# A change to a kernel

A Trainium2 kernel in Tile for eight cores. Each change is traced through the code before it is run; then its result is given, and at the end why.

## The inputs

From the reference program:

~~~python
D_MODEL = 1024
BATCH = 1
SEQ = 2048
DEPTH = 2
N_MIXERS = 3
BLOCK = 128
NORM_EPS = 1e-6
SB_HEADS = 16
SB_HEAD_DIM = 64
SB_WIDTH = SB_HEADS * SB_HEAD_DIM
MLA_HEADS = 8
MLA_NOPE_DIM = 128
MLA_ROPE_DIM = 64
MLA_QK_DIM = MLA_NOPE_DIM + MLA_ROPE_DIM
MLA_V_DIM = 128
MLA_Q_RANK = 256
MLA_KV_RANK = 128
MLA_WIDTH = MLA_HEADS * MLA_V_DIM
ROPE_THETA = 10000.0
SWA_HEADS = 16
SWA_KV_HEADS = 4
SWA_GROUP = SWA_HEADS // SWA_KV_HEADS
SWA_HEAD_DIM = 64
SWA_WINDOW = 128
SWA_WIDTH = SWA_HEADS * SWA_HEAD_DIM
kernel_name = 'hybrid_sb_mla_swa_gated_trunk'
_drawn_inputs = setup_float32
def setup_float32(seed: int = 0) -> dict:
    key = jax.random.key(0)
    ks = jax.random.split(key, 24)
    sb_in = 4 * SB_WIDTH
    mla_in = MLA_Q_RANK + MLA_KV_RANK + MLA_ROPE_DIM + MLA_WIDTH
    swa_in = SWA_WIDTH + 2 * SWA_KV_HEADS * SWA_HEAD_DIM + SWA_WIDTH
    return {
        'x': jax.random.normal(ks[0], (BATCH, SEQ, D_MODEL), jnp.float32),
        'l0_norm': _gain(ks[1], D_MODEL),
        'l0_w_in': _dense(ks[2], D_MODEL, sb_in),
        'l0_w_out': _dense(ks[3], SB_WIDTH, D_MODEL),
        'l1_norm': _gain(ks[4], D_MODEL),
        'l1_w_in': _dense(ks[5], D_MODEL, mla_in),
        'l1_q_a_norm': _gain(ks[6], MLA_Q_RANK),
        'l1_w_uq': _dense(ks[7], MLA_Q_RANK, MLA_HEADS * MLA_QK_DIM),
        'l1_kv_a_norm': _gain(ks[8], MLA_KV_RANK),
        'l1_w_ukv': _dense(ks[9], MLA_KV_RANK, MLA_HEADS * (MLA_NOPE_DIM + MLA_V_DIM)),
        'l1_q_head_norm': _gain(ks[10], MLA_QK_DIM),
        'l1_k_head_norm': _gain(ks[11], MLA_QK_DIM),
        'l1_w_out': _dense(ks[12], MLA_WIDTH, D_MODEL),
        'l2_norm': _gain(ks[13], D_MODEL),
        'l2_w_in': _dense(ks[14], D_MODEL, swa_in),
        'l2_q_head_norm': _gain(ks[15], SWA_HEAD_DIM),
        'l2_k_head_norm': _gain(ks[16], SWA_HEAD_DIM),
        'l2_sinks': 0.5 * jax.random.normal(ks[17], (SWA_HEADS,), jnp.float32),
        'l2_w_out': _dense(ks[18], SWA_WIDTH, D_MODEL),
        'l3_norm': _gain(ks[19], D_MODEL),
        'l3_w_in': _dense(ks[20], D_MODEL, sb_in),
        'l3_w_out': _dense(ks[21], SB_WIDTH, D_MODEL),
    }
def setup_float32(seed=0):
    import zlib
    import numpy as np
    out = dict(_drawn_inputs(seed))
    spreads = {}
    factors = {'l0_norm': 4.636,
     'l1_norm': 8.0,
     'l1_q_a_norm': 8.0,
     'l1_kv_a_norm': 8.0,
     'l1_q_head_norm': 8.0,
     'l1_k_head_norm': 8.0}
    for name, (base, spread) in spreads.items():
        noise = np.random.default_rng([zlib.crc32(name.encode()), seed]).standard_normal(out[name].shape)
        drawn = base * np.exp(spread * noise) if base else spread * noise
        out[name] = __import__('jax').numpy.asarray(drawn.astype(out[name].dtype))
    for name, factor in factors.items():
        out[name] = (out[name] * factor).astype(out[name].dtype)
    return out
def setup_inputs():
    return {k: jnp.asarray(v).astype(jnp.bfloat16) for k, v in setup_float32(0).items()}
~~~

## The kernel

This version passes the check below. Parts that the changes do not touch are left out, as marked.

~~~python
import math
import numpy as np
import ml_dtypes
import concourse.bass as bass
from concourse import mybir
AF = mybir.ActivationFunctionType
OP = mybir.AluOpType
AX = mybir.AxisListType
BF = mybir.dt.bfloat16
F16 = mybir.dt.float16
F32 = mybir.dt.float32
I32 = mybir.dt.int32
GROUPS = [list(range(8))]
S = 2048
D = 1024
EPS = 1e-6
CORES = ("core_a", "core_b", "hbm")
def input_shard_spec():
    return {
        "l1_w_uq": (None, CORES),
        "l1_w_ukv": (None, CORES),
    }
class _Off:
    def __init__(self, t, lo):
        self.t, self.lo = t, lo
    def __getitem__(self, idx):
        a, b, c = idx
        return self.t[a, b, c.start - self.lo:c.stop - self.lo]
def _consts():
    ident = np.eye(128, dtype=np.float32)
    i = np.arange(128)
    tri = np.where(i[:, None] > i[None, :], -1.0, 0.0).astype(np.float32)
    neg8 = np.full((128, 128), -1.0, np.float32)
    ones = np.ones((128, 128), np.float32)
    sel = np.zeros((128, 128), np.float32)
    sel[:64] = 1.0
    fold = np.tile(np.eye(64, dtype=np.float32), (2, 2))
    c = np.concatenate([ident, tri, neg8, ones, sel, fold], axis=1)
    half = 32
    inv = (10000.0 ** (-np.arange(half, dtype=np.float32) / half)).astype(np.float32)
    ang = inv[:, None] * np.arange(S, dtype=np.float32)[None, :]
    cos, sin = np.cos(ang), np.sin(ang)
    cs = np.concatenate([cos, cos, -sin, sin], axis=0).astype(np.float32)
    causal = np.where(i[None, :] <= i[:, None], 0.0, -1.0e9).astype(np.float32)
    dif = np.eye(128, dtype=np.float32) - np.eye(128, k=-1, dtype=np.float32)
    nxt = np.zeros((128, 128), np.float32)
    nxt[0, 127] = -1.0
    return np.concatenate([c, causal, dif, nxt], axis=1).astype(ml_dtypes.bfloat16), cs
class _Fill:
    def __init__(self):
        self.gens = []
    def add(self, *gens):
        self.gens.extend(gens)
    def step(self, n=1):
        while n and self.gens:
            try:
                next(self.gens[0])
                n -= 1
            except StopIteration:
                self.gens.pop(0)
    def drain(self):
        self.step(10 ** 9)
def take(g, n):
    for _ in range(n):
        next(g, None)
        yield
def _space(n):
    for _ in range(n):
        yield
def kernel(tc, ins, outs):
# ... lines 71 to 78 left out
    with tc.sbuf_pool(name="cst", bufs=1) as cst, \
# ... lines 80 to 82 left out
         tc.sbuf_pool(name="lp", bufs=13) as lp, \
         tc.psum_pool(name="pz", bufs=2) as pz, \
         tc.psum_pool(name="pm", bufs=2) as pm, \
         tc.psum_pool(name="po", bufs=2) as po, \
         tc.manual_schedule():
        warm = cst.tile([128, 2], F32, name="warm")
# ... lines 89 to 91 left out
        for a in range(2):
            t = act.tile([128, D], BF, name=f"xn{a}")
            for b in range(2):
                nc.sync.dma_start(out=t[b * 64:(b + 1) * 64, :], in_=x[0, bass.ds(pid * 64 + (2 * a + b) * 512, 64), :])
            xn.append(t)
        g0 = cst.tile([128, 8], BF, name="g0")
        nc.sync.dma_start(g0[:], ins["l0_norm"][:].rearrange("(k p) -> p k", p=128))
        cb = cst.tile([128, 9 * 128], BF, name="cb")
        nc.sync.dma_start(cb[:], c_dram[:, :])
        ident, tri, ones, sel, fold = (cb[:, 0:128], cb[:, 128:256], cb[:, 384:512], cb[:, 512:640], cb[:, 640:768])
        causal = cb[:, 768:896]
        dif = cb[:, 896:1024]
        nxt = cb[:, 1024:1152]
        w0 = wp.tile([128, 8, 512], BF, name="w0", tag="w0")
        def load_w0(js):
            for j in js:
                nc.sync.dma_start(
                    out=w0[:, :, j * 128:(j + 1) * 128],
                    in_=ins["l0_w_in"][:, bass.ds(pid * 128 + j * 1024, 128)].rearrange("(k p) f -> p k f", p=128))
        load_w0((0,))
        identf = cst.tile([128, 128], F32, name="identf")
        rmask = cst.tile([128, 8, 16], F32, name="rmask")
        nc.gpsimd.memset(rmask[:], 1.0)
        nc.gpsimd.memset(rmask[:, :, 0:1], 0.0)
        c64 = cst.tile([128, 1], F16, name="c64")
        nc.vector.memset(c64[:], 0.5)
        onesf = cst.tile([128, 128], F32, name="onesf")
        nc.gpsimd.memset(onesf[:], 1.0)
        def rstd(dst, ssq, dim, shape, extra=1.0):
            xs = wk.tile(shape, F32, name=f"nx{len(cnt)}", tag=f"nx{shape[1]}", bufs=1)
            t = wk.tile(shape, F32, name=f"nt{len(cnt)}", tag=f"nt{shape[1]}", bufs=1)
            cnt.append(0)
            nc.vector.tensor_scalar(xs[:], ssq, 1.0 / dim, EPS, OP.mult, OP.add)
            nc.vector.tensor_scalar(dst.bitcast(I32), xs[:].bitcast(I32), -0.5, 1597463007.0, OP.mult, OP.add)
            for it in range(2):
                nc.vector.scalar_tensor_tensor(t[:], dst, -0.5, dst, OP.mult, OP.mult)
# ... lines 128 to 130 left out
        xh = [lp.tile([128, 8, 128], F16, name=f"xh{a}", tag="L") for a in range(2)]
        x01 = wp.tile([128, 2, 8, 8, 64], F16, name="x01", tag="x01")
        x23 = wp.tile([128, 2, 8, 8, 64], F16, name="x23", tag="x23")
        xc = [x01[:, 0], x01[:, 1], x23[:, 0], x23[:, 1]]
        def gather_x(c):
            with tc.collective(replica_groups=GROUPS, shared_outs=[xc[c]], sems=1) as cc:
                (r,) = cc.sems
                inc = cc.remote_dma_broadcast_einops(xc[c], xh[c // 2][:, :, (c % 2) * 64:(c % 2) * 64 + 64], remote_sem=r, repeat="R p k t -> S p R k t")
                cc.wait_inc(r, inc, acquire=[xc[c]])
        s0 = wk.tile([128, 2], F32, name="s0", tag="s0", bufs=1)
        r0 = wk.tile([128, 2], F32, name="r0", tag="r0", bufs=1)
        for a in range(2):
            junk = lp.tile([128, D], BF, name=f"junk{a}", tag="L")
            nc.scalar.activation(junk[:], xn[a][:], AF.Square, accum_out=s0[:, a:a + 1])
        for a in range(2):
            rstd(r0[:, a:a + 1], s0[:, a:a + 1], D, [128, 1])
            dh = wk.tile([128, 128], F16, name=f"dh{a}", tag="dg", bufs=6)
            dl = wk.tile([128, 128], F16, name=f"dl{a}", tag="dg", bufs=6)
# ... lines 149 to 151 left out
            for q in range(2):
                pp = pm.tile([128, 4, 128], F32, name=f"xt{a}{q}", tag="mm")
# ... lines 154 to 164 left out
        qT = act.tile([128, S], F16, name="qT")
        kT = act.tile([128, S], F16, name="kT")
        sg = act.tile([128, S], F16, name="sg")
        v = act.tile([128, 16, 128], F16, name="v")
        dv = act.tile([128, 20, 128], F16, name="dv")
        v0n = act.tile([128, 128], F16, name="v0n")
        v0b = act.tile([128, 128], F32, name="v0b")
        og = act.tile([128, S], F16, name="og")
        nc.vector.memset(v0n[:], 0.0)
        mode = ["B", 0]
        def ps_tile(shape, name):
            if mode[0] == "A":
                mode[1] += 1
                if mode[1] % 3 == 0:
                    return po.tile(shape, F32, name=name, tag="o")
            return pm.tile(shape, F32, name=name, tag="mm")
        def proj0(c):
            cs = slice(c * 512, (c + 1) * 512)
            xT = xc[c]
            for n, (j, dst) in enumerate(((0, qT), (1, kT), (3, sg))):
                pp = ps_tile([128, 512], f"pj{c}{j}")
                for k in range(8):
                    nc.tensor.matmul(pp[:], w0[:, k, j * 128:(j + 1) * 128], xT[:, :, k, :], start=(k == 0), stop=(k == 7))
                    if k == 3:
                        yield
                nc.vector.tensor_copy(dst[:, cs], pp[:])
                yield
            pv = ps_tile([128, 4, 128], f"pv{c}")
            for t in range(4):
                for k in range(8):
                    for e in range(2):
                        nc.tensor.matmul(pv[e * 64:(e + 1) * 64, t, :], xT[:, t * 2 + e, k, :], w0[:, k, 256:384],
                                         start=(k == 0), stop=(k == 7), skip_group_check=True)
                if t == 1:
                    yield
            nc.vector.tensor_copy(v[:, c * 4:c * 4 + 4, :], pv[:])
            yield
            if c == 0:
                nc.vector.tensor_scalar(v0n[0:1, :], v[0:1, 0, :], -1.0, None, OP.mult)
                pb = pm.tile([128, 128], F32, name="pb", tag="mm")
                nc.tensor.matmul(pb[:], ones, v0n[:], start=True, stop=True)
                nc.vector.tensor_copy(v0b[:], pb[:])
            lo = 4 * c - 1 if c else 0
            for part in range(2 if c else 1):
                if part:
                    pd = pm.tile([128, 128], F32, name=f"pd{c}1", tag="mm")
                    blocks = [4 * c - 1]
                else:
                    pd = pm.tile([128, 4, 128], F32, name=f"pd{c}0", tag="mm")
                    blocks = range(4 * c, 4 * c + 4)
                for b in blocks:
                    dst = pd[:] if part else pd[:, b - 4 * c, :]
                    end = b == 4 * c + 3
                    nc.tensor.matmul(dst, dif, v[:, b, :], start=True, stop=end)
                    if not end:
                        nc.tensor.matmul(dst, nxt, v[:, b + 1, :], start=False, stop=True)
                if part:
                    nc.vector.tensor_copy(dv[:, c * 5 - 1, :], pd[:])
                else:
                    nc.vector.tensor_copy(dv[:, c * 5:c * 5 + 4, :], pd[:])
            yield
        L = {}
        W = {}
        A = {}
        TH = {}
        SL = {}
        OA = {}
        def phase_a(c):
            R = 4 * c + 4
            C = po.tile([128, 4, 2, 16], F32, name=f"C{c}", tag="o")
            nc.vector.memset(C[:], 0.0)
            def colsum(j):
                lt = L[c, j]
                for tb in range(max(0, j - 4 * c), 4):
                    for h in range(2):
                        nc.tensor.matmul(C[:, tb, h, R - 1 - j:R - j], lt[:, h, tb * 128:(tb + 1) * 128], ones[:, 0:1], start=True, stop=True)
            for j in range(4 * c + 3, -1, -1):
                lo = max(0, j - 4 * c) * 128
                ts = slice(c * 512 + lo, (c + 1) * 512)
                z = pz.tile([128, 2, 512], F32, name=f"za{c}_{j}", tag="z")
                for h in range(2):
                    hp = slice(h * 64, h * 64 + 64)
                    nc.tensor.matmul(z[:, h, lo:512], kT[hp, j * 128:(j + 1) * 128], qT[hp, ts], start=True, stop=True)
                if lo and c == 0:
                    lt = lp.tile([128, 2, 512], F16, name=f"L{c}_{j}", tag="L")
                elif lo:
                    lt = _Off(lp.tile([128, 2, 512 - lo], F16, name=f"L{c}_{j}", tag=f"L{lo}", bufs=1), lo)
                else:
                    lt = lp.tile([128, 2, 512], F16, name=f"L{c}_{j}", tag="L")
                nc.scalar.activation(lt[:, :, lo:512], z[:, :, lo:512], AF.Softplus, scale=0.125)
                if j >= 4 * c:
                    blk = lt[:, :, lo:lo + 128]
                    nc.gpsimd.affine_select(out=blk, in_=blk, pattern=[[0, 2], [1, 128]], compare_op=OP.is_gt, fill=0.0,
                                            base=0, channel_multiplier=-1)
                L[c, j] = lt
                if j + 2 <= 4 * c + 3:
                    colsum(j + 2)
                yield
            colsum(1)
            colsum(0)
            cum = wk.tile([128, 128], F32, name=f"cum{c}", tag="cum", bufs=2)
            nc.vector.tensor_tensor_scan(cum[:], rmask[:].rearrange("p a r -> p (a r)"), C[:].rearrange("p t h r -> p (t h r)"), 0.0,
                                         OP.mult, OP.add)
            W[c] = cum
            yield
        def phase_b(c):
            R = 4 * c + 4
            w = wk.tile([128, 4, 2, 17], F32, name=f"w{c}", tag="w", bufs=2)
            acc = wk.tile([128, 4, 2, 64], F32, name=f"acc{c}", tag="acc", bufs=2)
            ah = wk.tile([128, 4, 128], F16, name=f"ah{c}", tag="ah", bufs=2)
            A[c] = ah
            pend = []
            def setup():
                wv = w[:].rearrange("p t h r -> p (t h) r")
                nc.gpsimd.memset(wv[:, :, 0:1], 1.0)
                nc.scalar.activation(wv[:, :, 1:R + 1], W[c][:].rearrange("p (a r) -> p a r", a=8)[:, :, 0:R], AF.Exp, scale=-1.0)
                nc.vector.tensor_tensor(acc[:], v0b[:].rearrange("p (h d) -> p h d", h=2).unsqueeze(1).to_broadcast([128, 4, 2, 64]),
                                        w[:, :, :, R:R + 1].to_broadcast([128, 4, 2, 64]), OP.mult)
                nc.gpsimd.tensor_tensor(acc[:], acc[:], v[:, 4 * c:4 * c + 4, :].rearrange("p t (h d) -> p t h d", h=2), OP.add)
            def av(j, at):
                i = j - 4 * c
                lo = max(0, i)
                o = po.tile([128, 4, 2, 64], F32, name=f"o{c}_{j}", tag="o")
                jc, ji = j // 4, j % 4
                slot = jc * 5 + (3 if i == 3 else 4 if ji == 3 else ji)
                for tb in range(lo, 4):
                    for h in range(2):
                        nc.tensor.matmul(o[:, tb, h, :], at[:, h, tb * 128:(tb + 1) * 128], dv[:, slot, h * 64:(h + 1) * 64],
                                         start=True, stop=True)
                tmp = wk.tile([128, 4, 2, 64], F32, name=f"tm{c}_{j}", tag="tmp", bufs=3)
                nc.vector.tensor_tensor(tmp[:, lo:4], o[:, lo:4], w[:, lo:4, :, R - 1 - j:R - j].to_broadcast([128, 4 - lo, 2, 64]),
                                        OP.mult)
                dst = acc[:, lo:4] if j else ah[:].rearrange("p t (h d) -> p t h d", h=2)
                (nc.vector if j % 4 == 1 and c >= 2 else nc.gpsimd).tensor_tensor(dst, acc[:, lo:4], tmp[:, lo:4], OP.add)
            for j in range(4 * c + 3, -1, -1):
                i = j - 4 * c
                lo = max(0, i) * 128
                z = pz.tile([128, 2, 512], F32, name=f"zb{c}_{j}", tag="z")
                lt = L.pop((c, j))
                for h in range(2):
                    nc.tensor.matmul(z[:, h, lo:512], tri, lt[:, h, lo:512], start=True, stop=True)
                at = wk.tile([128, 2, 512], F16, name=f"at{c}_{j}", tag="at", bufs=3)
                nc.scalar.activation(at[:, :, lo:512], z[:, :, lo:512], AF.Exp)
                if i >= 0:
                    blk = at[:, :, lo:lo + 128]
                    nc.gpsimd.affine_select(out=blk, in_=blk, pattern=[[0, 2], [1, 128]], compare_op=OP.is_gt, fill=0.0,
                                            base=0, channel_multiplier=-1)
                if j == 4 * c + 2:
                    setup()
                pend.append((j, at))
                if len(pend) > 2:
                    av(*pend.pop(0))
                yield
            av(*pend.pop(0))
            th = wk.tile([128, 512], F16, name=f"th{c}", tag="th")
            nc.scalar.activation(th[:], sg[:, c * 512:(c + 1) * 512], AF.Tanh, scale=0.5)
            TH[c] = th
            yield
            av(*pend.pop(0))
        def finish_b(c):
            cs = slice(c * 512, (c + 1) * 512)
            sl = wk.tile([128, 512], F16, name=f"sl{c}", tag="sl")
            SL[c] = sl
            nc.vector.scalar_tensor_tensor(sl[:], TH[c][:], 1.0, sg[:, cs], OP.add, OP.mult)
            yield
        def finish_c(c):
            cs = slice(c * 512, (c + 1) * 512)
            sl = SL[c]
            ah = A[c]
            ot = pm.tile([128, 4, 128], F32, name=f"ot{c}", tag="mm")
            for t in range(4):
                nc.tensor.matmul(ot[:, t, :], ah[:, t, :], ident, start=True, stop=True)
            nc.vector.scalar_tensor_tensor(og[:, cs], ot[:].rearrange("p t f -> p (t f)"), 0.5, sl[:], OP.mult, OP.mult)
            OA[c] = exchange(f"oa{c}", og[:, cs].rearrange("p (s f) -> p s f", s=8), rearrange="R p S f -> S p R f",
                             shape=[128, 8, 64], bufs=2)
            yield
        def exchange(name, src, dt=F16, rearrange=None, repeat=None, shape=None, dst=None, tag=None, bufs=1):
            if dst is None:
                dst = wp.tile(shape, dt, name=name, tag=tag or "x" + name[:2], bufs=bufs)[:]
            with tc.collective(replica_groups=GROUPS, shared_outs=[dst], sems=1) as cc:
                (r,) = cc.sems
                inc = cc.remote_dma_broadcast_einops(dst, src, remote_sem=r, rearrange=rearrange, repeat=repeat)
                cc.wait_inc(r, inc, acquire=[dst])
            return dst
        wq = wp.tile([128, 2, 256], BF, name="wq")
        wkv = wp.tile([128, 256], BF, name="wkv")
        w1 = wp.tile([128, 8, 1536], BF, name="w1", tag="w1")
        wo0 = wp.tile([128, 8, D], BF, name="wo0", tag="wo")
        csk = cst.tile([128, 4, 64], F32, name="csk")
        gqa = cst.tile([128, 2], BF, name="gqa")
        gkva = cst.tile([128, 1], BF, name="gkva")
        g1 = cst.tile([128, 8], BF, name="g1")
        gn = cst.tile([128, 1], F32, name="gn")
        K = {}
        def hold(dst, srct):
            nc.gpsimd.tensor_copy(dst, srct)
        def load_small():
            uq = ins["l1_w_uq"][:, :].rearrange("(k p) f -> p k f", p=128)
            nc.sync.dma_start(out=wq[:, :, 0:192], in_=uq)
            nc.sync.dma_start(out=wq[:, :, 192:224], in_=uq[:, :, 160:192])
            nc.sync.dma_start(out=wq[:, :, 224:256], in_=uq[:, :, 128:160])
            nc.sync.dma_start(out=wkv[:], in_=ins["l1_w_ukv"][:, :])
            nc.sync.dma_start(gqa[:], ins["l1_q_a_norm"][:].rearrange("(k p) -> p k", p=128))
            nc.sync.dma_start(gkva[:], ins["l1_kv_a_norm"][:].rearrange("(k p) -> p k", p=128))
            nc.sync.dma_start(g1[:], ins["l1_norm"][:].rearrange("(k p) -> p k", p=128))
            nc.sync.dma_start(identf[:], id_dram[:, :])
            for c in range(4):
                nc.sync.dma_start(csk[:, c, :], cs_dram[:, bass.ds(pid * 64 + c * 512, 64)])
            rope_parts = [(128, 192), (160, 192), (128, 160)]
            for name, src_name, parts in (("gqn", "l1_q_head_norm", [(0, 128)]), ("gkn", "l1_k_head_norm", [(0, 128)]),
                                          ("gqr", "l1_q_head_norm", rope_parts), ("gkr", "l1_k_head_norm", rope_parts)):
                t = cst.tile([128, 1], BF, name=name)
                p = 0
                for a, b in parts:
                    nc.sync.dma_start(t[p:p + b - a, :], ins[src_name][a:b].unsqueeze(1))
                    p += b - a
                K[name] = t
        def convert_small():
            for name in ("gqn", "gkn", "gqr", "gkr"):
                t32 = cst.tile([128, 1], F32, name=name + "f")
                nc.gpsimd.tensor_copy(t32[:], K[name][:])
                K[name] = t32
            nc.gpsimd.tensor_tensor(gn[:], K["gqn"][:], K["gkn"][:], OP.mult)
            nc.gpsimd.tensor_scalar(csk[:], csk[:], K["gkr"][:, 0:1], None, OP.mult)
            nc.gpsimd.tensor_tensor(gn[:], K["gqn"][:], K["gkn"][:], OP.mult)
        def load_wo(dst, name):
            for q in range(4):
                nc.sync.dma_start(out=dst[:, 2 * q:2 * q + 2, :],
                                  in_=ins[name][256 * q:256 * q + 256, :].rearrange("(k p) f -> p k f", p=128))
        def load_w1():
            wi = ins["l1_w_in"][:, :].rearrange("(k p) f -> p k f", p=128)
            nc.sync.dma_start(out=w1[:, :, 0:448], in_=wi[:, :, 0:448])
            nc.sync.dma_start(out=w1[:, :, 448:480], in_=wi[:, :, 416:448])
            nc.sync.dma_start(out=w1[:, :, 480:512], in_=wi[:, :, 384:416])
            for q in range(4):
                nc.sync.dma_start(out=w1[:, :, 512 + 256 * q:768 + 256 * q], in_=wi[:, :, 448 + 256 * q:704 + 256 * q])
        gm = og
        X = {}
        G = {}
        def late_tiles():
            nonlocal x1, vm, qn, qr, kn, kr
            t = wp.tile([128, 4096], F16, name="late", tag="w0")
            x1 = t[:, 0:2048].rearrange("p (c m t) -> p c m t", c=4, m=8)
            vm = t[:, 2048:4096].rearrange("p (b f) -> p b f", b=16)
            t = wp.tile([128, 4, 2048], F16, name="qk", tag="x23")
            qn, qr, kn, kr = (t[:, i] for i in range(4))
        x1 = vm = qn = qr = kn = kr = None
        def mla_in(c):
# ... lines 413 to 415 left out
            sq = wk.tile([128, 8, 64], BF, name=f"sq1{c}", tag="sq1", bufs=1)
            x1g = wk.tile([128, 8, 64], F16, name=f"x1g{c}", tag="x1g", bufs=2)
# ... lines 418 to 428 left out
            r1 = wk.tile([128, 64], F32, name=f"r1{c}", tag="r1", bufs=2)
            pay = wk.tile([128, 5, 64], F16, name=f"pay{c}", tag="pay", bufs=1)
            gt = wk.tile([128, 8, 64], F16, name=f"gt{c}", tag="gt", bufs=3)
# ... lines 432 to 435 left out
            yield
            ps = ps_tile([128, 64], f"ssq1{c}")
            for k in range(8):
                nc.tensor.matmul(ps[:], ones, sq[:, k, :], start=(k == 0), stop=(k == 7))
            rstd(r1[:], ps[:], D, [128, 64])
            lat = wk.tile([128, 4, 64], F32, name=f"lat{c}", tag="lat", bufs=1)
            nc.vector.tensor_tensor(lat[:], pl[:], r1[:].unsqueeze(1).to_broadcast([128, 4, 64]), OP.mult)
            sq2 = wk.tile([128, 4, 64], BF, name=f"sq2{c}", tag="sq2", bufs=1)
            nc.vector.tensor_tensor(sq2[:], lat[:], lat[:], OP.mult)
            kc = wk.tile([128, 64], F16, name=f"kc{c}", tag="kc", bufs=1)
            nc.vector.tensor_tensor(kc[:], lat[:, 3, :], csk[:, c, :], OP.mult)
            pg = ps_tile([128, 8, 64], f"pg{c}")
            def gates(ms):
                for m in ms:
                    for k in range(8):
                        nc.tensor.matmul(pg[:, m, :], w1[:, k, 512 + m * 128:512 + (m + 1) * 128], x1g[:, k, :],
                                         start=(k == 0), stop=(k == 7))
            gates(range(4))
            yield
            gates(range(4, 8))
            yield
            ps2 = ps_tile([128, 4, 64], f"ssq2{c}")
            nc.tensor.matmul(ps2[:, 0, :], ones, sq2[:, 0, :], start=True, stop=False)
            nc.tensor.matmul(ps2[:, 0, :], ones, sq2[:, 1, :], start=False, stop=True)
            nc.tensor.matmul(ps2[:, 1, :], ones, sq2[:, 2, :], start=True, stop=False)
            nc.tensor.matmul(ps2[:, 1, :], ones, sq2[:, 2, :], start=False, stop=True)
            nc.tensor.matmul(ps2[:, 2, :], sel, sq2[:, 3, :], start=True, stop=True)
            nc.tensor.matmul(ps2[:, 3, :], fold, kc[:], start=True, stop=True)
            r2 = wk.tile([128, 128], F32, name=f"r2{c}", tag="r2", bufs=1)
            rstd(r2[:], ps2[:, 0:2, :].rearrange("p a b -> p (a b)"), 256, [128, 128])
            nc.vector.tensor_scalar(pay[:, 4, :], ps2[:, 2, :], 1.0 / 64, None, OP.mult)
            nc.vector.tensor_copy(pay[:, 3, :], ps2[:, 3, :])
            for m in range(2):
                nc.vector.scalar_tensor_tensor(pay[:, m, :], lat[:, m, :], gqa[:, m:m + 1], r2[:, 0:64], OP.mult, OP.mult)
            nc.vector.scalar_tensor_tensor(pay[:, 2, :], lat[:, 2, :], gkva[:, 0:1], r2[:, 64:128], OP.mult, OP.mult)
            X[c] = exchange(f"la{c}", pay[:], repeat="R p f t -> S p R f t", shape=[128, 8, 5, 64], bufs=2)
            nc.vector.tensor_tensor(gt[:], pg[:], r1[:].unsqueeze(1).to_broadcast([128, 8, 64]), OP.mult)
            G[c] = gt
            yield
        def mla_gate(c):
            gt = G[c]
            tt = wk.tile([128, 8, 64], F16, name=f"tt{c}", tag="tt", bufs=1)
            nc.scalar.activation(tt[:], gt[:], AF.Tanh, scale=0.5)
            nc.vector.scalar_tensor_tensor(gt[:], tt[:], 1.0, gt[:], OP.add, OP.mult)
            G[c] = exchange(f"ga{c}", gt[:], rearrange="R p S f -> S p R f", shape=[128, 8, 64], bufs=4)
            yield
        sc = 1.0 / math.sqrt(192.0)
        rqc = act.tile([128, 16], F32, name="rqc")
        CSQ = {}
        def up_ps(c, shape, name):
            if c < 3:
                return ps_tile(shape, name)
            return pz.tile(shape, F32, name=name, tag="z")
        def load_csq(c):
            CSQ[c] = wk.tile([128, 512], F32, name=f"csq{c}", tag="csq", bufs=1)
            nc.sync.dma_start(CSQ[c][:], cs_dram[:, c * 512:(c + 1) * 512])
        def mla_up(c):
            la = X[c]
            tail = c == 3
            cs = slice(c * 512, (c + 1) * 512)
            csq = CSQ.pop(c)
            kv = wk.tile([128, 2, 8, 64], F16, name=f"kv{c}", tag="kv", bufs=1)
            (nc.vector if tail else nc.gpsimd).tensor_copy(kv[:, 0], la[:, :, 2, :])
            (nc.vector if tail else nc.gpsimd).tensor_copy(kv[:, 1], la[:, :, 4, :])
            kvl, pe = (kv[:, i].rearrange("p r t -> p (r t)") for i in range(2))
            pn = up_ps(c, [128, 512], f"pn{c}")
            for k in range(2):
                nc.tensor.matmul(pn[:], wq[:, k, 0:128], la[:, :, k, :], start=(k == 0), stop=(k == 1))
            s1 = wk.tile([128, 512], BF, name=f"s1{c}", tag="th")
            nc.scalar.activation(s1[:], pn[:], AF.Square)
            nc.scalar.activation(qn[:, cs], pn[:], AF.Copy, scale=gn[:, 0:1])
            pr = up_ps(c, [128, 512], f"pr{c}")
            for k in range(2):
                nc.tensor.matmul(pr[:], wq[:, k, 128:256], la[:, :, k, :], start=(k == 0), stop=(k == 1))
            s2 = wk.tile([128, 512], BF, name=f"s2{c}", tag="sl")
# ... lines 511 to 517 left out
            s3 = wk.tile([128, 512], BF, name=f"s3{c}", tag="th")
            nc.scalar.activation(s3[:], pk[:], AF.Square)
            kt = wk.tile([128, 512], F32, name=f"kt{c}", tag="tmp", bufs=3)
# ... lines 521 to 529 left out
            rr = wk.tile([128, 8], F32, name=f"rr{c}", tag="rr")
            rstd(rr[:], ps[:], 192, [128, 8])
            dgs = []
            for t in range(4):
                dgk = wk.tile([128, 128], F32, name=f"dgk{c}{t}", tag="dgk", bufs=4)
# ... lines 535 to 550 left out
        P = {}
        def attn_s(tb, u):
            n = (tb + 1) * 128
            ts = slice(tb * 128, (tb + 1) * 128)
            w = min(1024, n - u * 1024)
            if u == 0:
                P[tb] = (wk.tile([128, 2], F32, name=f"nm{tb}", tag="nm", bufs=12), wk.tile([128, 2], F32, name=f"sm{tb}", tag="sm", bufs=12), [])
            nm, sm, p = P[tb]
            if n <= 512:
                z = pm.tile([128, 512], F32, name=f"s{tb}_{u}", tag="mm")
            else:
                z = pz.tile([128, 1024], F32, name=f"s{tb}_{u}", tag="z")
            for b in range(0, w, 512):
                e = min(512, w - b)
                ks = slice(u * 1024 + b, u * 1024 + b + e)
                last = u * 1024 + b + e == n
                nc.tensor.matmul(z[:, b:b + e], qn[:, ts], kn[:, ks], start=True, stop=False)
                nc.tensor.matmul(z[:, b:b + e], qr[:, ts], kr[:, ks], start=False, stop=not last)
                if last:
                    nc.tensor.matmul(z[:, b + e - 128:b + e], ident, causal, start=False, stop=True)
            mx = wk.tile([128, 1], F32, name=f"mx{tb}{u}", tag="mx")
            nc.vector.reduce_max(mx[:], z[:, 0:w], axis=AX.X)
            nc.vector.tensor_scalar(nm[:, u:u + 1], mx[:], rqc[:, tb:tb + 1], -1.0, OP.mult, OP.mult)
            pu = lp.tile([128, 1024], F16, name=f"p{tb}_{u}", tag="L")
            p.append(pu)
            nc.scalar.activation(pu[:, 0:w], z[:, 0:w], AF.Exp, bias=nm[:, u:u + 1], scale=rqc[:, tb:tb + 1],
                                 accum_out=sm[:, u:u + 1])
        def attn_n1(tb):
            nm, sm, p = P[tb]
            dg = []
            f = nn = None
            if len(p) == 2:
                nn = wk.tile([128, 1], F32, name=f"nn{tb}", tag="nn", bufs=10)
                nc.vector.tensor_tensor(nn[:], nm[:, 0:1], nm[:, 1:2], OP.min)
                f = wk.tile([128, 2], F32, name=f"f{tb}", tag="f", bufs=10)
            P[tb] = (nm, sm, p, dg, f, nn)
        def attn_n2(tb):
            nm, sm, p, dg, f, nn = P[tb]
            if f is not None:
                nc.scalar.activation(f[:], nm[:], AF.Exp, bias=nn[:, 0:1], scale=-1.0)
        def attn_n3(tb):
            nm, sm, p, dg, f, nn = P[tb]
            dg.extend(wk.tile([128, 128], F16, name=f"dg{tb}{u}", tag="dg", bufs=6) for u in range(len(p)))
            rs = wk.tile([128, 2], F32, name=f"rs{tb}", tag="rs", bufs=4)
            if f is not None:
                nc.vector.tensor_tensor(sm[:], sm[:], f[:], OP.mult)
                nc.vector.tensor_tensor(rs[:, 0:1], sm[:, 0:1], sm[:, 1:2], OP.add)
                nc.vector.reciprocal(rs[:, 0:1], rs[:, 0:1])
                for u in range(2):
                    nc.vector.tensor_scalar(dg[u][:], ident, f[:, u:u + 1], rs[:, 0:1], OP.mult, OP.mult)
            else:
                nc.vector.reciprocal(rs[:, 0:1], sm[:, 0:1])
                nc.vector.tensor_scalar(dg[0][:], ident, rs[:, 0:1], None, OP.mult)
        O = {}
        def attn_t(tb, u):
            p, dg = P[tb][2:4]
            nb = min(8, tb + 1 - 8 * u)
            pt = lp.tile([128, 8, 128], F16, name=f"pt{tb}_{u}", tag="L")
            for b0 in range(0, nb, 4):
                b1 = min(nb, b0 + 4)
                pp = pm.tile([128, 4, 128], F32, name=f"tp{tb}_{u}{b0}", tag="mm")
                for b in range(b0, b1):
                    nc.tensor.matmul(pp[:, b - b0, :], p[u][:, b * 128:(b + 1) * 128], dg[u][:], start=True, stop=True)
                (nc.scalar.copy if b0 == 0 else nc.vector.tensor_copy)(pt[:, b0:b1, :], pp[:, 0:b1 - b0, :])
            O[tb, u] = pt
        def attn_o(tb, u):
            pt = O.pop((tb, u))
            nb = min(8, tb + 1 - 8 * u)
            if u == 0:
                O[tb] = po.tile([128, 128], F32, name=f"om{tb}", tag="o")
            o = O[tb]
            last = u == tb // 8
            for b in range(nb):
                nc.tensor.matmul(o[:], vm[:, 8 * u + b, :], pt[:, b, :], start=(u == 0 and b == 0), stop=(last and b == nb - 1))
            if last:
                ts = slice(tb * 128, (tb + 1) * 128)
                nc.vector.scalar_tensor_tensor(gm[:, ts], o[:], 0.5, G[tb // 4][:].rearrange("p r t -> p (r t)")[:, (tb % 4) * 128:(tb % 4 + 1) * 128], OP.mult, OP.mult)
        def units_of(tbs):
            return [(tb, u) for tb in tbs for u in range(tb // 8 + 1)]
        def attn_first(tbs):
            prev = None
            for tb, u in units_of(tbs):
                if prev is not None:
                    attn_n2(prev)
                    prev = None
                attn_s(tb, u)
                if u == tb // 8:
                    attn_n1(tb)
                    prev = tb
                yield
            attn_n2(prev)
        def attn_second(tbs):
            us = units_of(tbs)
            n = len(us)
            for k in range(n + 2):
                if k < n and us[k][1] == 0:
                    attn_n3(us[k][0])
                if 1 <= k <= n:
                    attn_t(*us[k - 1])
                if k >= 2:
                    attn_o(*us[k - 2])
                yield
        def attn(tbs, lag=4):
            a, b = attn_first(tbs), attn_second(tbs)
            n = len(units_of(tbs))
            for k in range(n + lag + 2):
                if k >= lag - 1:
                    next(b, None)
                if k <= n:
                    next(a, None)
                yield
        def mla_out(c):
            ob = exchange(f"ob{c}", gm[:, c * 512:(c + 1) * 512].rearrange("p (s f) -> p s f", s=8),
                          rearrange="R p S f -> S p R f", shape=[128, 8, 64], tag="xoa", bufs=2)
            yield
            if c % 2 == 0:
                YB[0] = wp.tile([128, 2, 8, 512], BF, name=f"yb{c}", tag=("wo", "w1")[c // 2])
            pp = po.tile([128, 512], F32, name=f"fo{c}", tag="o")
            for m in range(4):
                for n in range(2):
                    nc.tensor.matmul(pp[n * 64:n * 64 + 64, m * 128:(m + 1) * 128], x1[:, c, n * 4 + m, :], ident,
                                     start=(m == 0), stop=False, skip_group_check=True)
            yield
            for k in range(8):
                for n in range(2):
                    nc.tensor.matmul(pp[n * 64:n * 64 + 64, :], ob[:, k, :], wo1[:, k, n * 512:(n + 1) * 512],
                                     start=False, stop=(k == 7), skip_group_check=True)
                if k == 3:
                    yield
            y = wk.tile([128, 512], BF, name=f"y{c}", tag="ah", bufs=2)
            nc.vector.tensor_copy(y[:], pp[:])
            ya = exchange(f"ya{c}", y[:], dt=BF, repeat="R p f -> S p R f", dst=YB[0][:, c % 2])
            for n in range(2):
                nc.sync.dma_start(out=out[0, c * 512:(c + 1) * 512, n * 512:(n + 1) * 512].rearrange("(r t) f -> t r f", r=8),
                                  in_=ya[n * 64:n * 64 + 64])
            yield
        YB = [None]
        id_dram = nc.inline_tensor(np.eye(128, dtype=np.float32))
        F = _Fill()
        def main(gen, n):
            for _ in gen:
                F.step(n)
        def step(g, n=1):
            for _ in range(n):
                next(g, None)
        p0, p1, p2, p3 = (proj0(c) for c in range(4))
        step(p0, 8)
        hold(wq[0:1, 0, 0:1], x23[0:1, 1, 0, 0, 0:1])
        load_small()
        hold(wo0[0:1, :, 0:1], x23[0:1, 1, 0, 0, 0:8].unsqueeze(2))
        load_wo(wo0, "l0_w_out")
        hold(w1[0:1, 0, 0:1536:256], x23[0:1, 1, 0, 0, 0:6])
        load_w1()
        mode[0] = "A"
        F.add(p0, p1)
        main(phase_a(0), 2)
        F.drain()
        wo1 = wp.tile([128, 8, D], BF, name="wo1", tag="x01")
        load_wo(wo1, "l1_w_out")
        F.add(p2)
        main(phase_a(1), 1)
        mode[0] = "B"
        F.add(take(p3, 5))
        main(phase_b(0), 1)
        convert_small()
        F.drain()
        F.add(finish_b(0), take(p3, 1), finish_c(0))
        main(phase_b(1), 1)
        F.drain()
        mode[0] = "A"
        load_csq(0)
        step(p3, 1)
        F.add(finish_b(1), p3)
        def after_p3():
            late_tiles()
            yield
        F.add(finish_c(1), after_p3(), _space(1), mla_in(0))
        main(phase_a(2), 1)
        mode[0] = "B"
        F.add(mla_gate(0), mla_up(0), mla_in(1))
        main(phase_b(2), 1)
        F.drain()
        mode[0] = "A"
        F.add(finish_b(2), mla_up(1), finish_c(2), _space(1), mla_in(2))
        main(phase_a(3), 1)
        mode[0] = "B"
        F.add(mla_gate(1), mla_gate(2), mla_up(2), attn(range(4)))
        main(phase_b(3), 1)
        F.drain()
        mode[0] = "A"
        m3, u3, o0, o1, o2, o3 = mla_in(3), mla_up(3), mla_out(0), mla_out(1), mla_out(2), mla_out(3)
        s1, t1 = attn_first(range(4, 12)), attn_second(range(4, 12))
        step(o0)
        step(s1, 2)
        F.add(finish_b(3), finish_c(3))
        F.drain()
        step(s1, 3)
        for _ in m3:
            step(s1)
        F.add(mla_gate(3))
        F.drain()
        step(s1, 9)
        step(t1, 3)
        step(o0)
        step(t1, 1)
        step(o0)
        step(t1, 1)
        step(u3)
        step(t1, 2)
        step(o1)
        step(o0, 9)
        step(u3)
        step(t1, 2)
        step(u3)
        step(o1)
        step(t1, 1)
        step(o1)
        step(u3, 3)
        att = attn((15, 14, 13, 12))
        step(t1, 1)
        step(att, 1)
        step(t1, 1)
        step(o1, 9)
        step(att, 1)
        step(t1, 9)
        step(o2)
        step(att, 3)
        step(o2, 9)
        step(att, 99)
        step(o3, 9)
~~~

## The check

Each version is built for the chip and then run in the instruction-level simulator with its race detector on. The run must end, and the outputs must be finite and agree with the reference within bounds. A version can fail by a data race, a semaphore race, a deadlock, NaN or inf, wrong values, a read of memory that it has not written, or a refusal by the build. The simulator fills memory that was never written with NaN and refuses most reads of bytes that still belong to an earlier tile. Tile gives a tile its slot at its first write; tiles of one tag take their slots in the order in which the code first writes them, while other ready work may be reordered; a deadlock over slots is found when the kernel is built.

## Change 1, to the kernel above

~~~diff
--- before.py
+++ after.py
@@ -45,7 +45,8 @@
     dif = np.eye(128, dtype=np.float32) - np.eye(128, k=-1, dtype=np.float32)
     nxt = np.zeros((128, 128), np.float32)
     nxt[0, 127] = -1.0
-    return np.concatenate([c, causal, dif, nxt], axis=1).astype(ml_dtypes.bfloat16), cs
+    upper = np.triu(np.ones((128, 128), np.float32), 1)
+    return np.concatenate([c, causal, dif, nxt, upper], axis=1).astype(ml_dtypes.bfloat16), cs
 class _Fill:
     def __init__(self):
         self.gens = []
@@ -96,12 +97,13 @@
             xn.append(t)
         g0 = cst.tile([128, 8], BF, name="g0")
         nc.sync.dma_start(g0[:], ins["l0_norm"][:].rearrange("(k p) -> p k", p=128))
-        cb = cst.tile([128, 9 * 128], BF, name="cb")
+        cb = cst.tile([128, 10 * 128], BF, name="cb")
         nc.sync.dma_start(cb[:], c_dram[:, :])
         ident, tri, ones, sel, fold = (cb[:, 0:128], cb[:, 128:256], cb[:, 384:512], cb[:, 512:640], cb[:, 640:768])
         causal = cb[:, 768:896]
         dif = cb[:, 896:1024]
         nxt = cb[:, 1024:1152]
+        upper = cb[:, 1152:1280]
         w0 = wp.tile([128, 8, 512], BF, name="w0", tag="w0")
         def load_w0(js):
             for j in js:
@@ -307,8 +309,7 @@
                 nc.scalar.activation(at[:, :, lo:512], z[:, :, lo:512], AF.Exp)
                 if i >= 0:
                     blk = at[:, :, lo:lo + 128]
-                    nc.gpsimd.affine_select(out=blk, in_=blk, pattern=[[0, 2], [1, 128]], compare_op=OP.is_gt, fill=0.0,
-                                            base=0, channel_multiplier=-1)
+                    nc.vector.tensor_tensor(blk, blk, upper.unsqueeze(1).to_broadcast([128, 2, 128]), OP.mult)
                 if j == 4 * c + 2:
                     setup()
                 pend.append((j, at))
@@ -453,6 +454,8 @@
             gates(range(4))
             yield
             gates(range(4, 8))
+            if not tail:
+                nc.vector.tensor_tensor(gt[:], pg[:], r1[:].unsqueeze(1).to_broadcast([128, 8, 64]), OP.mult)
             yield
             ps2 = ps_tile([128, 4, 64], f"ssq2{c}")
             nc.tensor.matmul(ps2[:, 0, :], ones, sq2[:, 0, :], start=True, stop=False)
@@ -469,7 +472,8 @@
                 nc.vector.scalar_tensor_tensor(pay[:, m, :], lat[:, m, :], gqa[:, m:m + 1], r2[:, 0:64], OP.mult, OP.mult)
             nc.vector.scalar_tensor_tensor(pay[:, 2, :], lat[:, 2, :], gkva[:, 0:1], r2[:, 64:128], OP.mult, OP.mult)
             X[c] = exchange(f"la{c}", pay[:], repeat="R p f t -> S p R f t", shape=[128, 8, 5, 64], bufs=2)
-            nc.vector.tensor_tensor(gt[:], pg[:], r1[:].unsqueeze(1).to_broadcast([128, 8, 64]), OP.mult)
+            if tail:
+                nc.vector.tensor_tensor(gt[:], pg[:], r1[:].unsqueeze(1).to_broadcast([128, 8, 64]), OP.mult)
             G[c] = gt
             yield
         def mla_gate(c):
@@ -485,7 +489,7 @@
         def up_ps(c, shape, name):
             if c < 3:
                 return ps_tile(shape, name)
-            return pz.tile(shape, F32, name=name, tag="z")
+            return ps_tile(shape, name)
         def load_csq(c):
             CSQ[c] = wk.tile([128, 512], F32, name=f"csq{c}", tag="csq", bufs=1)
             nc.sync.dma_start(CSQ[c][:], cs_dram[:, c * 512:(c + 1) * 512])
@@ -568,6 +572,7 @@
                 nc.tensor.matmul(z[:, b:b + e], qr[:, ts], kr[:, ks], start=False, stop=not last)
                 if last:
                     nc.tensor.matmul(z[:, b + e - 128:b + e], ident, causal, start=False, stop=True)
+            Z[tb, u] = z
             mx = wk.tile([128, 1], F32, name=f"mx{tb}{u}", tag="mx")
             nc.vector.reduce_max(mx[:], z[:, 0:w], axis=AX.X)
             nc.vector.tensor_scalar(nm[:, u:u + 1], mx[:], rqc[:, tb:tb + 1], -1.0, OP.mult, OP.mult)
@@ -577,87 +582,88 @@
                                  accum_out=sm[:, u:u + 1])
         def attn_n1(tb):
             nm, sm, p = P[tb]
-            dg = []
             f = nn = None
             if len(p) == 2:
-                nn = wk.tile([128, 1], F32, name=f"nn{tb}", tag="nn", bufs=10)
+                nn = wk.tile([128, 1], F32, name=f"nn{tb}", tag="nn", bufs=6)
                 nc.vector.tensor_tensor(nn[:], nm[:, 0:1], nm[:, 1:2], OP.min)
-                f = wk.tile([128, 2], F32, name=f"f{tb}", tag="f", bufs=10)
-            P[tb] = (nm, sm, p, dg, f, nn)
+                f = wk.tile([128, 2], F32, name=f"f{tb}", tag="f", bufs=6)
+            P[tb] = (nm, sm, p, f, nn)
         def attn_n2(tb):
-            nm, sm, p, dg, f, nn = P[tb]
+            nm, sm, p, f, nn = P[tb]
             if f is not None:
                 nc.scalar.activation(f[:], nm[:], AF.Exp, bias=nn[:, 0:1], scale=-1.0)
-        def attn_n3(tb):
-            nm, sm, p, dg, f, nn = P[tb]
-            dg.extend(wk.tile([128, 128], F16, name=f"dg{tb}{u}", tag="dg", bufs=6) for u in range(len(p)))
-            rs = wk.tile([128, 2], F32, name=f"rs{tb}", tag="rs", bufs=4)
-            if f is not None:
-                nc.vector.tensor_tensor(sm[:], sm[:], f[:], OP.mult)
-                nc.vector.tensor_tensor(rs[:, 0:1], sm[:, 0:1], sm[:, 1:2], OP.add)
-                nc.vector.reciprocal(rs[:, 0:1], rs[:, 0:1])
-                for u in range(2):
-                    nc.vector.tensor_scalar(dg[u][:], ident, f[:, u:u + 1], rs[:, 0:1], OP.mult, OP.mult)
-            else:
-                nc.vector.reciprocal(rs[:, 0:1], sm[:, 0:1])
-                nc.vector.tensor_scalar(dg[0][:], ident, rs[:, 0:1], None, OP.mult)
+        Z = {}
         O = {}
-        def attn_t(tb, u):
-            p, dg = P[tb][2:4]
+        def attn_t(tb, u, inplace):
+            p = P[tb][2][u]
             nb = min(8, tb + 1 - 8 * u)
             pt = lp.tile([128, 8, 128], F16, name=f"pt{tb}_{u}", tag="L")
+            z = Z.pop((tb, u))
             for b0 in range(0, nb, 4):
                 b1 = min(nb, b0 + 4)
-                pp = pm.tile([128, 4, 128], F32, name=f"tp{tb}_{u}{b0}", tag="mm")
+                if inplace:
+                    pp = z[:, b0 * 128:b0 * 128 + 512].rearrange("p (a b) -> p a b", a=4)
+                else:
+                    pp = pm.tile([128, 4, 128], F32, name=f"tp{tb}_{u}{b0}", tag="mm")[:]
                 for b in range(b0, b1):
-                    nc.tensor.matmul(pp[:, b - b0, :], p[u][:, b * 128:(b + 1) * 128], dg[u][:], start=True, stop=True)
+                    nc.tensor.matmul(pp[:, b - b0, :], p[:, b * 128:(b + 1) * 128], ident, start=True, stop=True)
                 (nc.scalar.copy if b0 == 0 else nc.vector.tensor_copy)(pt[:, b0:b1, :], pp[:, 0:b1 - b0, :])
             O[tb, u] = pt
         def attn_o(tb, u):
             pt = O.pop((tb, u))
             nb = min(8, tb + 1 - 8 * u)
             if u == 0:
-                O[tb] = po.tile([128, 128], F32, name=f"om{tb}", tag="o")
-            o = O[tb]
-            last = u == tb // 8
+                O[tb] = po.tile([128, 3, 128], F32, name=f"om{tb}", tag="o")
             for b in range(nb):
-                nc.tensor.matmul(o[:], vm[:, 8 * u + b, :], pt[:, b, :], start=(u == 0 and b == 0), stop=(last and b == nb - 1))
-            if last:
-                ts = slice(tb * 128, (tb + 1) * 128)
-                nc.vector.scalar_tensor_tensor(gm[:, ts], o[:], 0.5, G[tb // 4][:].rearrange("p r t -> p (r t)")[:, (tb % 4) * 128:(tb % 4 + 1) * 128], OP.mult, OP.mult)
-        def units_of(tbs):
-            return [(tb, u) for tb in tbs for u in range(tb // 8 + 1)]
-        def attn_first(tbs):
-            prev = None
-            for tb, u in units_of(tbs):
-                if prev is not None:
-                    attn_n2(prev)
-                    prev = None
-                attn_s(tb, u)
-                if u == tb // 8:
-                    attn_n1(tb)
-                    prev = tb
-                yield
-            attn_n2(prev)
-        def attn_second(tbs):
-            us = units_of(tbs)
+                nc.tensor.matmul(O[tb][:, u, :], pt[:, b, :], vm[:, 8 * u + b, :], start=(b == 0), stop=(b == nb - 1))
+            if u < tb // 8:
+                return
+            nm, sm, p, f, nn = P[tb]
+            rs = wk.tile([128, 2], F32, name=f"rs{tb}", tag="rs", bufs=4)
+            on = wk.tile([128, 128], F16, name=f"on{tb}", tag="dg", bufs=6)
+            if u:
+                nc.vector.tensor_tensor(sm[:], sm[:], f[:], OP.mult)
+                nc.vector.tensor_tensor(rs[:, 0:1], sm[:, 0:1], sm[:, 1:2], OP.add)
+                nc.vector.reciprocal(rs[:, 0:1], rs[:, 0:1])
+                nc.vector.tensor_scalar(f[:], f[:], rs[:, 0:1], None, OP.mult)
+                o0 = wk.tile([128, 128], F32, name=f"o0{tb}", tag="o0", bufs=2)
+                nc.vector.tensor_scalar(o0[:], O[tb][:, 0, :], f[:, 0:1], None, OP.mult)
+                nc.vector.scalar_tensor_tensor(on[:], O[tb][:, 1, :], f[:, 1:2], o0[:], OP.mult, OP.add)
+            else:
+                nc.vector.reciprocal(rs[:, 0:1], sm[:, 0:1])
+                nc.vector.tensor_scalar(on[:], O[tb][:, 0, :], rs[:, 0:1], None, OP.mult)
+            P[tb] = on
+        def attn_f(tb):
+            on = P.pop(tb)
+            om = O.pop(tb)
+            nc.tensor.matmul(om[:, 2, :], on[:], ident, start=True, stop=True)
+            ts = slice(tb * 128, (tb + 1) * 128)
+            ga = G[tb // 4].rearrange("p r t -> p (r t)")[:, (tb % 4) * 128:(tb % 4 + 1) * 128]
+            nc.vector.scalar_tensor_tensor(gm[:, ts], om[:, 2, :], 0.5, ga, OP.mult, OP.mult)
+        def attn(tbs, inplace=()):
+            us = [(tb, u) for tb in tbs for u in range((tb // 8 if tb >= 0 else 0) + 1)]
             n = len(us)
-            for k in range(n + 2):
-                if k < n and us[k][1] == 0:
-                    attn_n3(us[k][0])
-                if 1 <= k <= n:
-                    attn_t(*us[k - 1])
-                if k >= 2:
-                    attn_o(*us[k - 2])
-                yield
-        def attn(tbs, lag=4):
-            a, b = attn_first(tbs), attn_second(tbs)
-            n = len(units_of(tbs))
-            for k in range(n + lag + 2):
-                if k >= lag - 1:
-                    next(b, None)
-                if k <= n:
-                    next(a, None)
+            for k in range(n + 5):
+                i = k - 1
+                if 0 <= i < n and us[i][0] >= 0 and us[i][0] in inplace:
+                    attn_t(*us[i], True)
+                i = k - 2
+                if 0 <= i < n and us[i][0] >= 0 and us[i][0] not in inplace:
+                    attn_t(*us[i], False)
+                i = k - 1
+                done = us[i][0] if 0 <= i < n and us[i][0] >= 0 and us[i][1] == us[i][0] // 8 else None
+                if done is not None:
+                    attn_n2(done)
+                if k < n and us[k][0] >= 0:
+                    attn_s(*us[k])
+                    if us[k][1] == us[k][0] // 8:
+                        attn_n1(us[k][0])
+                i = k - 4
+                if 0 <= i < n and us[i][0] >= 0 and us[i][1] == us[i][0] // 8:
+                    attn_f(us[i][0])
+                i = k - 3
+                if 0 <= i < n and us[i][0] >= 0:
+                    attn_o(*us[i])
                 yield
         def mla_out(c):
             ob = exchange(f"ob{c}", gm[:, c * 512:(c + 1) * 512].rearrange("p (s f) -> p s f", s=8),
@@ -695,24 +701,24 @@
                 next(g, None)
         p0, p1, p2, p3 = (proj0(c) for c in range(4))
         step(p0, 8)
+        mode[0] = "A"
+        F.add(p0, p1)
+        main(phase_a(0), 2)
+        F.drain()
         hold(wq[0:1, 0, 0:1], x23[0:1, 1, 0, 0, 0:1])
         load_small()
         hold(wo0[0:1, :, 0:1], x23[0:1, 1, 0, 0, 0:8].unsqueeze(2))
         load_wo(wo0, "l0_w_out")
         hold(w1[0:1, 0, 0:1536:256], x23[0:1, 1, 0, 0, 0:6])
         load_w1()
-        mode[0] = "A"
-        F.add(p0, p1)
-        main(phase_a(0), 2)
-        F.drain()
         wo1 = wp.tile([128, 8, D], BF, name="wo1", tag="x01")
         load_wo(wo1, "l1_w_out")
         F.add(p2)
         main(phase_a(1), 1)
+        convert_small()
         mode[0] = "B"
         F.add(take(p3, 5))
         main(phase_b(0), 1)
-        convert_small()
         F.drain()
         F.add(finish_b(0), take(p3, 1), finish_c(0))
         main(phase_b(1), 1)
@@ -739,42 +745,35 @@
         F.drain()
         mode[0] = "A"
         m3, u3, o0, o1, o2, o3 = mla_in(3), mla_up(3), mla_out(0), mla_out(1), mla_out(2), mla_out(3)
-        s1, t1 = attn_first(range(4, 12)), attn_second(range(4, 12))
         step(o0)
-        step(s1, 2)
+        att = attn((4, 5, 6, 7, 8, 9, 10, 11, -1, -1, -1, -1, 15, 14, 13, 12), range(4, 12))
+        step(att, 2)
         F.add(finish_b(3), finish_c(3))
         F.drain()
-        step(s1, 3)
+        step(att, 2)
         for _ in m3:
-            step(s1)
+            step(att)
         F.add(mla_gate(3))
         F.drain()
-        step(s1, 9)
-        step(t1, 3)
+        step(att)
         step(o0)
-        step(t1, 1)
         step(o0)
-        step(t1, 1)
-        step(u3)
-        step(t1, 2)
-        step(o1)
+        step(att)
         step(o0, 9)
         step(u3)
-        step(t1, 2)
+        step(att)
+        step(u3)
+        step(att)
         step(u3)
         step(o1)
-        step(t1, 1)
-        step(o1)
-        step(u3, 3)
-        att = attn((15, 14, 13, 12))
-        step(t1, 1)
-        step(att, 1)
-        step(t1, 1)
+        step(att)
+        step(o1, 2)
+        step(att)
+        step(u3, 9)
         step(o1, 9)
-        step(att, 1)
-        step(t1, 9)
+        step(att, 3)
         step(o2)
-        step(att, 3)
+        step(att, 2)
         step(o2, 9)
         step(att, 99)
         step(o3, 9)
~~~

### Trace

1. Hunks in order.
- `_consts`: adds `upper` (`np.triu(...,1)`); the constant array goes from 9 to 10 blocks of 128.
- `cb`: 1152 to 1280 columns, new view `cb[:, 1152:1280]`.
- `phase_b`: the diagonal `affine_select` on `at` becomes a VectorE multiply by `upper`.
- `mla_in`: the `gt` product moves before a yield when `not tail`.
- `up_ps`: c = 3 takes `ps_tile` (tags "mm"/"o") instead of "z".
- `attn_s` records `Z[tb, u]`; `attn_n3` goes; `attn_t` may transpose into `z`; `attn_o` makes a [q, f] result in `po` [128,3,128], normalises it to `on` (tag "dg"); `attn_f` transposes it back; `attn` is one pipeline.
- Loads move after `phase_a(0)`, `convert_small` before `phase_b(0)`; the tail order is rewritten.

2. Constant. `c` holds six blocks, then causal, dif, nxt, upper: index 9 is column 1152. `cb` holds 1280 columns. The lines that make `c_dram` are left out. The growth is 256 bytes per partition.

3. Does the mask match? `affine_select` kept elements where free index − partition > 0. `np.triu(.,1)` is 1 exactly there. Before masking, `at` is Exp of tri (−1/0) times a masked Softplus, so it is at most 1: no inf times 0. `blk` is [128,2,128] F16, `upper` BF broadcast to the same shape, both in SBUF from partition 0. VectorE may do it; `av` reads `at` later through Tile's dependencies. Same values.

4. `gt` early. For c < 3, `gates(range(4, 8))` has finished every row of `pg`, and `r1` was written by `rstd`. `gt` has three buffers and c = 0..2 use one each. `tail` is not set in the printed part of `mla_in`; three lines at its head are left out, so its definition cannot be checked. Reading nothing into that, the arithmetic is unchanged.

5. Moved loads. `load_small`, `load_wo` and `load_w1` now follow `phase_a(0)` and its drain. First readers: `convert_small` after `phase_a(1)`, and `mla_in(0)` in `phase_a(2)`. All follow. `hold` reads `x23`, whose tag is reused only in `late_tiles`, later. `wo1` takes "x01" after p0 and p1 have been drained, as before. `convert_small` comes after `load_small`, and `csk`, `gn` are read later still.

6. Attention algebra. `p` is [q, keys]; with `ident` the matmul gives [keys, q], copied to `pt`. `matmul(O[:,u,:], pt, vm)` gives [q, f]. For two units f = exp(nn − nm_u), sm·f summed, reciprocal, f·rs, then o0·f0 + o1·f1: the joined softmax. `on` transposed gives [f, q], as `gm` expects, times 0.5 and the gate. `attn_n2` writes `f` at step i+1, before `attn_o` at i+3. `G` after `mla_gate` is the AP that `exchange` returns, so `.rearrange` applies directly.

7. Three groups in one bank of `O[tb]`: could a `start` spoil another? u = 0 ends (`stop`) before u = 1 starts, and both before column block 2. The Trainium skill's PSUM page says `first_mm` clears bits, not data, and nothing accumulates further in a finished group. The old values stay readable.

8. In-place transpose. Range 4..11 has n ≥ 640, so `z` is [128,1024] from `pz`, two banks. tb = 4: nb = 5, pieces `z[:, 0:512]` and `z[:, 512:1024]`, of which one block is written and read. `reduce_max` and Exp read `z` before; PE waits for both through Tile. ScalarE reads bank 0 while PE or VectorE is in bank 1. Slots: step k runs `attn_t(k-1)`, releasing that `z`, then `attn_s(k)`; two `z` at most. Tags "L", "f", "nn" hold at most a few units each: 13 and 6 suffice.

9. `attn(range(4))` inside `phase_b(3)`: `inplace=()`, so `pm` is used, transiently. One `O` in `po` leaves one slot for each `av` tile, which is released within the same call. No knot.

10. Tail `po` slots (two). Units: 0–3 are tb 4–7, 4–11 are tb 8–11, 12–15 blanks, 16–23 tb 15..12. `attn_f` (k−4) precedes `attn_o` (k−3), so one `O` is live between steps. During m3 (k = 4..7, if the omitted lines yield nothing) a `ps_tile` on "o" takes the other slot: pl and ps2 can both be there, but pl is read into `lat` before ps2. On that count k = 9 has fo0 plus `O(9)`: two. `step(o0, 9)` frees fo0. Then, if the omitted lines yield nothing, u3 runs with `O(9)` or `O(10)` and one free slot.

11. The tight place, if the omitted lines yield nothing: `step(o1, 2)` writes fo1 and leaves it open; `step(att)` is k = 13, which frees `O(10)` and writes `O(11)`. Next is `step(u3, 9)`. Would a `ps_tile` there go to `po`? Mode is "A", so every third does. If one did, on that assumption its slot would need fo1 (closed in the later `step(o1, 9)`) or `O(11)` (closed at k = 15): PE would wait on its own later instructions. Before the change c = 3 used "z" here. Which tiles remain in u3 after three steps, and the count modulo 3, lie in left-out lines of `mla_up`; the printed pn and pr stand first, with no yield shown between them. The hazard is neither closed nor shown.

12. Order of data in the tail. o1 exchanges `gm` of tb 4..7: `attn_f(7)` is at k = 7, before. o2 needs tb 8..11: `attn_f(11)` is at k = 15, before. `attn_s(15,0)` at k = 16 follows the end of u3. Blocks 12..15 use `pm` after u3 is done. o3 follows `step(att, 99)`. fo2 plus one `O` fit two slots.

13. Weighing. Masks, algebra, flags, slots of "z" and "L", and moved loads hold on printed lines. The one place that could fail is step 11, a slot deadlock at build, decided by unseen allocations. The riskiest new access that is settled is the transpose into `z`, closed by `attn_t(*us[i], True)` running before the next `attn_s`. The forecast is a pass, with the deadlock as the main alternative.

Verdict before the run: it passes the check (chance of passing: 60 in 100).

### Result

The version passed the check.

## Why change 1 passed

A near version read memory that it had not written, or went out of bounds:

~~~text
concourse.bass_interp.WorkerFailure: Worker process crashed during simulation: 1 (exit code 1), 2 (exit code 1), 3 (exit code 1), 4 (exit code 1), 6 (exit code 1), 7 (exit code 1), 8 (exit code 1)
Worker 1 raised RuntimeError: Attempt to read data for sbuf tensor qk_1183 (id: 116) accessed memory that's potentially conflicting with
- x23_151 (line 135, id: 19)
(The other workers' errors are in this exception's `raised`, and on stderr.)
~~~

From that version to this one:

~~~diff
--- before.py
+++ after.py
@@ -642,27 +642,26 @@
             nc.vector.scalar_tensor_tensor(gm[:, ts], om[:, 2, :], 0.5, ga, OP.mult, OP.mult)
         def attn(tbs, inplace=()):
-            us = [(tb, u) for tb in tbs for u in range(tb // 8 + 1)]
+            us = [(tb, u) for tb in tbs for u in range((tb // 8 if tb >= 0 else 0) + 1)]
             n = len(us)
-            tl = 2
             for k in range(n + 5):
                 i = k - 1
-                if 0 <= i < n and us[i][0] in inplace:
+                if 0 <= i < n and us[i][0] >= 0 and us[i][0] in inplace:
                     attn_t(*us[i], True)
                 i = k - 2
-                if 0 <= i < n and us[i][0] not in inplace:
+                if 0 <= i < n and us[i][0] >= 0 and us[i][0] not in inplace:
                     attn_t(*us[i], False)
                 i = k - 1
-                done = us[i][0] if 0 <= i < n and us[i][1] == us[i][0] // 8 else None
+                done = us[i][0] if 0 <= i < n and us[i][0] >= 0 and us[i][1] == us[i][0] // 8 else None
                 if done is not None:
                     attn_n2(done)
-                if k < n:
+                if k < n and us[k][0] >= 0:
                     attn_s(*us[k])
                     if us[k][1] == us[k][0] // 8:
                         attn_n1(us[k][0])
                 i = k - 4
-                if 0 <= i < n and us[i][1] == us[i][0] // 8:
+                if 0 <= i < n and us[i][0] >= 0 and us[i][1] == us[i][0] // 8:
                     attn_f(us[i][0])
                 i = k - 3
-                if 0 <= i < n:
+                if 0 <= i < n and us[i][0] >= 0:
                     attn_o(*us[i])
                 yield
@@ -748,5 +747,5 @@
         m3, u3, o0, o1, o2, o3 = mla_in(3), mla_up(3), mla_out(0), mla_out(1), mla_out(2), mla_out(3)
         step(o0)
-        att = attn(range(4, 16), range(4, 12))
+        att = attn((4, 5, 6, 7, 8, 9, 10, 11, -1, -1, -1, -1, 15, 14, 13, 12), range(4, 12))
         step(att, 2)
         F.add(finish_b(3), finish_c(3))
@@ -762,8 +761,14 @@
         step(att)
         step(o0, 9)
-        for _ in u3:
-            step(att)
+        step(u3)
+        step(att)
+        step(u3)
+        step(att)
+        step(u3)
         step(o1)
         step(att)
+        step(o1, 2)
+        step(att)
+        step(u3, 9)
         step(o1, 9)
         step(att, 3)
~~~

The change could most easily have broken in the joined tail pipeline, where blocks 12 to 15 may be scored before `mla_up(3)` has written their columns of `qn`, `qr`, `kn`, `kr`. These are views of tile `qk` on tag "x23". Tile's dependencies follow code order, so a read written ahead of its producer gets no wait for it, and those columns still hold the earlier `x23` tile. The message names exactly this pair of tiles.

In the near version `attn(range(4, 16), range(4, 12))` made unit 12 block 12. If the context lines match, `for _ in u3: step(att)` ran from k = 12. So `attn_s(12, 0)` came straight after the first segment of `u3`. It reads columns 1536 to 1663 of `qn` and `qr`; `attn_s(12, 1)`, one step later, reads the same columns of `kn` and `kr`. Only `mla_up(3)` writes these columns, and the refused read met one that it had not yet written. Which one is not printed, because most of `mla_up` is left out.

The passing version puts four `-1` units at 12 to 15, and the `>= 0` guards make them issue no work of their own while blocks 10 and 11 drain. `step(u3, 9)` comes after k = 15, and `step(att, 3)` covers k = 16 to 18. Unit 16, block 15, is thus scored only after `u3` has issued everything.

On a chip. No chip run of this version is shown, and a pass in the simulator leaves that open.

The trace in hindsight. The forecast was right. Step 12 decides it: "`attn_s(15,0)` at k = 16 follows the end of u3". The recount agrees: 2 + 2 + 6 + 1 + 1 steps reach k = 11, then 12, 13, 14, 15, then `step(u3, 9)`, then 16 to 18. The step does not say which tile would have been read unwritten, and the last step named the transpose into `z` as the riskiest access instead. The pass settles step 11's doubt: the build found no slot deadlock. Steps 4, 10, 11 and 12 rested partly on left-out lines of `mla_in` and `mla_up`.

To carry over. When stages are merged into one step-driven pipeline, count the steps to the first unit that needs a late producer's columns, and check that the producer's generator has been run to its end in the code before that step.
